# A change to a kernel

A Trainium2 kernel in Tile. Each change is traced through the code before it is run; then its result is given, and at the end why.

## The inputs

From the reference program:

~~~python
D_MODEL = 1024
BATCH = 1
SEQ = 2048
DEPTH = 1
GRID_W = 64
CTX_LEN = 256
HG_DK = 128
HG_HEADS = (D_MODEL // 2) // HG_DK
HG_DV = (D_MODEL // 2) // HG_HEADS
HG_WIDTH = HG_HEADS * HG_DV
RET_HEADS = 4
RET_DK = (D_MODEL // 2) // RET_HEADS
RET_DV = RET_DK
RET_WIDTH = RET_HEADS * RET_DV
MIX_WIDTH = HG_WIDTH + RET_WIDTH
CHUNK = 64
D_FF = ((8 * D_MODEL // 3 + 127) // 128) * 128
CONV_W = 3
ROPE_THETA = 10000.0
EPS = 1e-6
IN_SIZES = (HG_HEADS * HG_DK, HG_WIDTH, HG_HEADS * HG_DK, HG_HEADS * HG_DK, HG_WIDTH,
            RET_HEADS * RET_DK, RET_HEADS * RET_DK, RET_WIDTH, RET_WIDTH)
IN_WIDTH = sum(IN_SIZES)
IN_OFFSETS = tuple(sum(IN_SIZES[:i + 1]) for i in range(len(IN_SIZES) - 1))
kernel_name = 'hymba_hgrn2_retention_convffn_dit_block'
_drawn_inputs = setup_inputs
def setup_inputs(seed: int = 0) -> dict:
    key = jax.random.key(seed)
    ks = jax.random.split(key, 19)
    f32 = jnp.float32
    def nrm(k, shape, s):
        return jax.random.normal(k, shape, f32) * s
    x = nrm(ks[0], (BATCH, SEQ, D_MODEL), 1.0)
    c = nrm(ks[1], (BATCH, D_MODEL), 1.0)
    ctx = nrm(ks[2], (BATCH, CTX_LEN, D_MODEL), 1.0)
    c_ctx = nrm(ks[3], (D_MODEL,), 1.0)
    w_mod = nrm(ks[4], (DEPTH, D_MODEL, 6 * D_MODEL), 0.5 * D_MODEL ** -0.5)
    b_mod = nrm(ks[5], (DEPTH, 6 * D_MODEL), 0.02)
    norm1_g = 1.0 + nrm(ks[6], (DEPTH, D_MODEL), 0.02)
    w_in = nrm(ks[7], (DEPTH, D_MODEL, IN_WIDTH), D_MODEL ** -0.5)
    hgrn_lb = nrm(ks[8], (2, DEPTH + 1, HG_HEADS * HG_DK), 0.1)
    hgrn_norm_g = 1.0 + nrm(ks[9], (DEPTH, HG_WIDTH), 0.02)
    base = jnp.log(2.0 ** (5.0 + jnp.arange(RET_HEADS, dtype=f32)) - 1.0)
    ret_decay = base + nrm(ks[10], (DEPTH, 2, RET_HEADS), 0.01)
    ret_norm_g = 1.0 + nrm(ks[11], (DEPTH, RET_WIDTH), 0.02)
    w_out = nrm(ks[12], (DEPTH, MIX_WIDTH, D_MODEL), MIX_WIDTH ** -0.5)
    norm2_g = 1.0 + nrm(ks[13], (DEPTH, D_MODEL), 0.02)
    w_up = nrm(ks[14], (DEPTH, D_MODEL, 2 * D_FF), D_MODEL ** -0.5)
    conv_w = nrm(ks[15], (DEPTH, CONV_W, D_FF), CONV_W ** -0.5)
    conv_b = nrm(ks[16], (DEPTH, D_FF), 0.01)
    w_down = nrm(ks[17], (DEPTH, D_FF, D_MODEL), D_FF ** -0.5)
    final_g = 1.0 + nrm(ks[18], (D_MODEL,), 0.02)
    return {'x': x, 'c': c, 'ctx': ctx, 'c_ctx': c_ctx, 'w_mod': w_mod, 'b_mod': b_mod,
            'norm1_g': norm1_g, 'w_in': w_in, 'hgrn_lb': hgrn_lb, 'hgrn_norm_g': hgrn_norm_g,
            'ret_decay': ret_decay, 'ret_norm_g': ret_norm_g, 'w_out': w_out, 'norm2_g': norm2_g,
            'w_up': w_up, 'conv_w': conv_w, 'conv_b': conv_b, 'w_down': w_down, 'final_g': final_g}
def setup_inputs(seed=0):
    import zlib
    import numpy as np
    out = dict(_drawn_inputs(seed))
    spreads = {}
    factors = {'ctx': 3.39,
     'c_ctx': 3.307,
     'norm1_g': 5.401,
     'hgrn_lb': 3.385,
     'hgrn_norm_g': 8.0,
     'ret_norm_g': 8.0,
     'norm2_g': 8.0,
     'conv_b': 8.0,
     'final_g': 2.899}
    for name, (base, spread) in spreads.items():
        noise = np.random.default_rng([zlib.crc32(name.encode()), seed]).standard_normal(out[name].shape)
        drawn = base * np.exp(spread * noise) if base else spread * noise
        out[name] = __import__('jax').numpy.asarray(drawn.astype(out[name].dtype))
    for name, factor in factors.items():
        out[name] = (out[name] * factor).astype(out[name].dtype)
    return out
~~~

## The kernel

This version passes the check below. Parts that the changes do not touch are left out, as marked.

~~~python
from contextlib import ExitStack, nullcontext
from itertools import chain, islice
import numpy as np
import concourse.bass as bass
import concourse.tile as tile
from concourse import mybir
F32 = mybir.dt.float32
F16 = mybir.dt.float16
BF16 = mybir.dt.bfloat16
I32 = mybir.dt.int32
U8 = mybir.dt.uint8
AF = mybir.ActivationFunctionType
ALU = mybir.AluOpType
PSUM = bass.MemoryType.PSUM
P = 128
SEQ = 2048
D = 1024
KT = D // P
G = 512
NG = SEQ // G
CT = 256
NH = 4
FF = 2816
NF = FF // P
NJ = NF // 2
NIN = 4608
EPS = 1e-6
WR = 2
KL = 4
B = 32
LEVELS = (1, 2, 4, 8, 16, 32, 64)
PAIRED = (2, 8)
V_N1, V_N2, V_LB, V_HN, V_RN, V_BM = 0, 8, 16, 32, 36, 40
NV = 88
KEPT = ("K0", "K1", "Q0", "Q1", "FG", "KTt", "ou0")
BANKS = dict(pj=3, sc=2, tu=3)
BUFS = dict(z=14, vg=7, q=4, wr=2, xs=3, Kl=KL, A=2, gate=NG + 1)
H = G // 2
RING = 10
SEQUENCE = 0, 1, 5, 6, 4, 3, 2
HALVES = np.arange(P).reshape(2, 2, 32).transpose(1, 0, 2).reshape(P)
def view(t, off, dims):
    return bass.AP(t.tensor, t.offset + off, [t.ap[0]] + dims)
class Kern:
    def __init__(self, ctx, tc, I, out, dbg=None):
        self.ctx, self.tc, self.nc, self.I, self.out = ctx, tc, tc.nc, I, out
# ... lines 47 to 62 left out
    def rstd_v(self, ssq, n, count):
# ... lines 64 to 68 left out
        for _ in range(3):
# ... lines 70 to 73 left out
    def ps(self, tag, shape, name):
        return self.psum.tile(shape, F32, tag=tag, bufs=BANKS[tag], name=name)
    def mm3(self, ps, lhs, rhs, start, stop):
        mm = self.nc.tensor.matmul
        mm(ps, lhs(0), rhs(0), start=start, stop=False, skip_group_check=True)
        mm(ps, lhs(0), rhs(1), start=False, stop=False, skip_group_check=True)
        mm(ps, lhs(1), rhs(0), start=False, stop=stop, skip_group_check=True)
# ... lines 81 to 92 left out
    def allsum(self, cols, tag="tu"):
        o = self.ps(tag, [P, 1], "allsum")
        n = cols.shape[-1]
        for i in range(n):
            self.nc.tensor.matmul(o, self.onesq, cols[:, i:i + 1], start=i == 0, stop=i == n - 1, skip_group_check=True)
        return o
    def allsum16(self, cols, tag):
        both = self.wp.tile([P, 1], BF16, tag="both", bufs=2, name="both")
        self.nc.vector.tensor_tensor(both, cols[:, 0:1], cols[:, 1:2], ALU.add)
        o = self.ps(tag, [P, 1], "allsum")
        self.nc.tensor.matmul(o, view(self.onesb, 0, [[0, P]]), both, start=True, stop=True, skip_group_check=True)
        return o
    def allmax(self, col, tag="tu"):
        row = self.ps(tag, [1, P], "row")
        self.nc.tensor.matmul(row, col, self.ident, start=True, stop=True, skip_group_check=True)
# ... lines 108 to 110 left out
        self.nc.tensor.matmul(o, view(self.ones[0:1], 0, [[0, P]]), m, start=True, stop=True, skip_group_check=True)
        return o
    def setup(self):
        nc, tc, ctx, I = self.nc, self.tc, self.ctx, self.I
        self.psum = ctx.enter_context(tc.tile_pool(name="psum", bufs=1, space=PSUM))
        self.cp = cp = ctx.enter_context(tc.tile_pool(name="const", bufs=1))
        self.wp = ctx.enter_context(tc.tile_pool(name="weights", bufs=1))
# ... lines 118 to 121 left out
        self.actd = [[dp.tile([P, NJ, 2, G], F16, name=f"actd{m}{t}") for t in range(2)] for m in range(7)]
        self.wdd = {m: dp.tile([P, NJ, G], F32, name=f"wdd{m}") for m in (3, 4, 5, 6)}
        self.wod = [dp.tile([P, 2, 2, 512], F16, name=f"wod{k}") for k in range(KT)]
        self.mixctx = ExitStack()
        self.mp = self.mixctx.enter_context(tc.tile_pool(name="mix", bufs=1))
        self.ep = ep = self.mixctx.enter_context(tc.tile_pool(name="early", bufs=1, side="right"))
        self.hxd = [[dp.tile([P, 4, 2, H], F16, name=f"hxd{g}{m}") for m in range(7)] for g in range(NG)]
        self.hc = [ep.tile([P, 4, 2, P], F16, name=f"hc{m}") for m in range(7)]
        self.X = {}
        self.ident = cp.tile([P, P], F32, name="ident")
        self.masks = ep.tile([P, 5 * B], U8, name="masks")
# ... lines 133 to 136 left out
        self.onesq = view(self.ones, 0, [[0, P]])
# ... lines 138 to 142 left out
        self.ssqB = cp.tile([P, NH, NG], F32, name="ssqB")
# ... lines 144 to 146 left out
        self.silb = self.mp.tile([P, KT, B], F32, tag="Tb", bufs=1, name="silb")
        nc.vector.memset(self.silb, 0.0)
        self.sel = ep.tile([P, 2], F32, name="sel")
        mp = self.mp
        sc = mp.tile([2 * KT, P], F32, tag="Kl", bufs=KL, name="s_c")
        q = nc.gpsimd
        nc.scalar.dma_start(sc[0:8], I["c"].rearrange("o (a p) -> (o a) p", p=P))
        nc.scalar.dma_start(sc[8:16], I["c_ctx"].rearrange("(a p) -> a p", p=P))
# ... lines 155 to 157 left out
        s2 = mp.tile([NV, P], F32, tag="Kl", bufs=KL, name="s2")
# ... lines 159 to 165 left out
        s1 = mp.tile([4 * NF, P], F32, tag="Kl", bufs=KL, name="s1")
# ... lines 167 to 169 left out
        nc.tensor.transpose(p0[:, :16], sc, self.ident[:16, :16])
        cc = p0[:, :16].rearrange("p (d k) -> p k d", d=2)
        si = self.silb[:, :, :2]
        nc.scalar.activation(si, cc, AF.Sigmoid)
        nc.vector.tensor_tensor(si, si, cc, ALU.mult)
        nc.vector.tensor_copy(self.silc, self.silb[:, :, 0])
        nc.vector.tensor_reduce(self.sel, view(self.ident, 0, [[1, 2], [B, P // B]]), mybir.AxisListType.X, ALU.add)
        self.smalls = s2, s1
    def small_vectors(self):
# ... lines 179 to 186 left out
        mf = self.mp.tile([P, 5 * B], F32, tag="Kl", bufs=KL, name="mf")
        nc.gpsimd.dma_start(mf, self.I["masks"])
        nc.vector.tensor_copy(self.masks, mf)
    def lower_bounds(self):
        nc = self.nc
        a = view(self.sv, V_LB, [[8, 2], [1, 4]])
        b = view(self.sv, V_LB + 4, [[8, 2], [1, 4]])
        tmp = self.mp.tile([P, 24], F32, tag="Ta", bufs=1, name="tmp")
        m = tmp[:, 0:8].rearrange("p (d h) -> p d h", d=2)
        e = tmp[:, 8:24].rearrange("p (s d h) -> p s d h", s=2, d=2)
        nc.vector.tensor_tensor(m, a, b, ALU.max)
        nc.vector.tensor_tensor(e[:, 0], a, m, ALU.subtract)
        nc.vector.tensor_tensor(e[:, 1], b, m, ALU.subtract)
        nc.scalar.activation(e, e, AF.Exp)
        nc.scalar.activation(self.wp.tile([P, 1], F32, tag="rk", bufs=2, name="table"), e[:, 0, 0, 0:1], AF.Sigmoid)
        nc.vector.tensor_tensor(m, e[:, 0], e[:, 1], ALU.add)
# ... lines 203 to 217 stand in the diff
            self.moded = nc.tensor.matmul(ps[:, j, :nr], rows[:, j * P:(j + 1) * P], sel, start=True, stop=True, skip_group_check=True)
        o = self.modT[:, :nr, 4 * j4:4 * j4 + 4].rearrange("p d j -> p j d")
        bm = view(self.sv, V_BM + 4 * j4, [[1, 4], [0, nr]])
        nc.vector.tensor_tensor(o, ps[:, :, :nr], bm, ALU.add)
    def mod_loads(self):
        nc = self.nc
        self.items0[0][0]()
        self.wm = {}
        for j4, places in ((2, ("hx",) * 4), (3, ("hx",) * 4), (0, KEPT[:4]), (1, ("FG", "KTt", "ou0", "ou1"))):
            self.wm[j4] = []
            for k, tag in zip(range(0, KT, 2), places):
                w = self.slot_tile([P, 2, 512], F32, tag, "wm")
                nc.sync.dma_start(w, self.I["w_mod"][j4, :, k:k + 2])
                self.wm[j4] += [w[:, i] for i in range(2)]
            if j4 == 2:
                self.items0[4][0]()
                self.items0[5][0]()
                place = [h.rearrange("p k a t -> p (k a t)").bitcast(F32) for h in self.hc]
                place.append(self.slot_tile([P, G], F32, "qs", "x3"))
                self.x3 = self.load_rows(NG - 1, place)
    def mod_first(self, j4):
        nc = self.nc
# ... lines 240 to 246 stand in the diff
        wsrc = self.I["w_mod"][j4]
        st = {}
        def item(k0):
            def load():
                st[k0] = w = [self.slot_tile([P, 512], F32, "q", "wm") for _ in range(2)]
                for kk in range(2):
                    nc.sync.dma_start(w[kk], wsrc[:, k0 + kk])
            def comp():
                if k0 == 0:
                    st["acc"] = self.slot_tile([P, 512], F32, "FG", "macc")
                acc, w = st["acc"], st[k0]
                with self.tc.issue_after(self.mark.ins):
# ... lines 259 to 264 left out
                if k0 + 2 == KT:
                    self.mod_rows(acc, 1, j4)
            return load, comp
        return [item(k0) for k0 in range(0, KT, 2)]
    def tick(self, n=2):
        later = []
        for comp, *rest in self.loaded:
            comp()
            if rest:
                later.append(rest)
        now, self.todo = self.todo[:n], self.todo[n:]
        for load, *comps in now:
            if load:
                load()
            later.append(comps)
        self.loaded = later
    def slot_tile(self, shape, dt, tag, name):
        if tag == "hx":
            return self.ep.tile(shape, dt, tag=tag, bufs=RING, name=name)
        pool = self.wp if tag in ("z", "vg", "q", "wr") else self.kp if tag in KEPT else self.fp if tag[0] in "xy" else self.mp
        return pool.tile(shape, dt, tag=tag, bufs=BUFS.get(tag, 1), name=name)
    def modulation(self, cpool, pool, gain, sc, sh, dqcol, room=1.0):
        nc = self.nc
        n = gain.shape[-1]
        shp = list(sc.shape)
        A = cpool.tile(shp, F32, name=f"A{dqcol}")
        B = cpool.tile(shp, F32, name=f"B{dqcol}")
        U = pool.tile(shp, F32, tag="ra", bufs=4, name="modu")
        nc.vector.tensor_scalar(U, sc, 1.0, None, ALU.add)
# ... lines 294 to 297 left out
        for i, (v, n) in enumerate(((U, 2.0 * D), (sh, 2.0))):
# ... lines 299 to 306 left out
        s, i = self.pow2(self.wp, (self.allmax if dqcol else self.allsum)(q[:, 0:1]), 1, "w")
        nc.vector.tensor_copy(self.dqx[:, dqcol:dqcol + 1], i)
        self.plain = U, sh, s
        nc.vector.tensor_scalar(A, U, s, None, ALU.mult)
        nc.vector.tensor_scalar(B, sh, s, None, ALU.mult)
        return A, B, None
    def load_rows(self, g, place):
        src = self.I["ctx"][0] if g is None else self.I["x"][0, g * G:(g + 1) * G]
        xn = [place[2 * i:2 * i + 2] for i in range(len(place) // 2)]
        for i, x in enumerate(xn):
# ... lines 317 to 336 stand in the diff
        for i in range(nt):
            for h in range(2):
                if h:
                    nc.scalar.activation(xn[i][h], xn[i][h], AF.Copy, scale=r[:, i:i + 1])
                else:
                    nc.vector.tensor_scalar(xn[i][h], xn[i][h], r[:, i:i + 1], None, ALU.mult)
        return xn
    def transposed(self, xn, k, bank):
        tp = self.ps(bank, [P, G], "tp")
        for i, x in enumerate(xn):
            self.nc.tensor.transpose(tp[:, i * P:(i + 1) * P], x[k // 4][:, k % 4 * P:(k % 4 + 1) * P], self.ident)
        return tp[:, :len(xn) * P]
    def first_blocks(self, g, xn, places, bank, plain=False):
        nc = self.nc
        n = len(xn) * P // 2
        which = int(g is None)
        X = self.hc if g is None else [None] * 7
        if g is not None:
            self.X[g] = X
        def pair(m, u, v):
            if X[m] is None:
                X[m] = self.slot_tile([P, 4, 2, H], F16, "hx", "hx")
            o = X[m][:, u]
            if plain:
                cast = nc.scalar.activation(o[:, :, 0], v, AF.Copy, scale=s)
                self.tail = nc.vector.scalar_tensor_tensor(o[:, :, 1], v, s, o[:, :, 0], ALU.mult, ALU.subtract), cast
            else:
                cast = nc.scalar.copy(o[:, :, 0], v)
                self.tail = nc.vector.tensor_tensor(o[:, :, 1], v, o[:, :, 0], ALU.subtract), cast
            if u.stop == 4 and g is not None:
                nc.sync.dma_start(self.hxd[g][m], X[m])
        sub = lambda o, x, y: nc.vector.tensor_tensor(o, x, y, ALU.subtract)
        A, B, s = self.plain if plain else self.mod1
        late, b = [], []
        for k0 in (0, 2):
            f = [places[k0 + r]() for r in range(2)]
            units = [(slice(k0, k0 + 2), f)] if len(f[0]) == len(f[1]) == 1 else [(slice(k0 + i, k0 + i + 1), []) for i in range(2)]
            for i in range(2):
                k = k0 + i
# ... lines 376 to 382 stand in the diff
                        nc.vector.tensor_scalar(at[r], tp, ka, kb, ALU.mult, ALU.add)
                    else:
                        nc.scalar.activation(at[r], tp, AF.Identity, bias=kb, scale=ka)
                if len(units) == 2 or i:
                    u = units[i if len(units) == 2 else 0][0]
                    both = [v[0][:, :, :2 * n] for v in f] if len(units) == 1 else [view(v, 0, [[0, 1], [1, 2 * n]]) for v in at]
                    b.append((u, [both[r][:, :, c * n:(c + 1) * n] for r in range(2) for c in range(2)]))
                    for r in range(2):
                        late.append((r, u, both[r][:, :, :n]))
                        if not plain:
                            pair(*late.pop())
# ... lines 394 to 421 left out
    def places(self, tags, name, parts=1):
        def piece(tag, size, i, st):
            if not st:
                st.append(self.slot_tile([P, size], F32, tag, name))
# ... lines 426 to 432 left out
    def with_blocks(self, proj, blocks):
        for j in range(18):
            next(proj)
            if j in (5, 6, 7, 8, 9) or j > 11:
                next(blocks, None)
            yield
        yield from chain(proj, blocks)
    def features(self, h, g, ms=SEQUENCE):
        if g in self.X:
            return self.X.pop(g)
        X = [None] * 7
        for m in ms:
            X[m] = self.slot_tile([P, 4, 2, H], F16, "hx", "hx")
# ... lines 446 to 467 left out
    def unit(self, mm, shape, banks, temps, evac, lin=(None, None), first=False):
        nc = self.nc
        add = nc.vector.tensor_tensor
        if first:
            u, t4, tb = temps
            p0 = self.ps(banks[0], shape, "p0")
            mm(p0, 0, True)
            nc.scalar.copy(u, p0)
            yield
            mm(p0, 1, False)
# ... lines 478 to 480 left out
            mm(p4, 4, True)
            nc.scalar.copy(t4, p4)
            yield
            mm(p4, 2, False)
            yield
            p5 = self.ps(banks[0], shape, "p5")
            mm(p5, 5, True)
# ... lines 488 to 492 left out
            mm(p6, 6, True)
            nc.scalar.copy(tb, p6)
            add(tb, tb, t4, ALU.add)
            yield
            mm(p6, 3, False)
# ... lines 498 to 503 left out
        def kept(o, ps, f):
            if lin[f] is None:
                nc.scalar.copy(o, ps)
# ... lines 507 to 510 left out
        mm(pa, 0, True)
# ... lines 512 to 514 left out
        mm(pb, 1, True)
        evac(0, 0, pb, s0)
        yield
        mm(pa, 5, False)
# ... lines 519 to 521 left out
        mm(pc, 6, True)
        kept(s6, pc, 1)
        yield
        mm(pa, 4, False)
        evac(1, 1, pa, s6)
        yield
        mm(pc, 3, False)
        evac(1, 0, pc, su)
        yield
        mm(pa, 2, False)
# ... lines 532 to 543 left out
    def head_unit(self, mm, shape, evac, lin=(None, None), first=False):
# ... lines 545 to 551 left out
    def fm(self, W, X, n):
        def mm(ps, m, start, stop=True, w=None):
# ... lines 554 to 557 left out
    def tm(self, W, X, n):
        def mm(ps, m, start, stop=True, w=None):
# ... lines 560 to 571 left out
        pa = self.ps("pj", shape, "pa")
# ... lines 573 to 575 left out
        pb = self.ps("pj", shape, "pb")
# ... lines 577 to 584 left out
    def pair_blocks(self, raws, W, s, neg, eng):
        nc = self.nc
        def emit(m, v):
            sc = neg if m == 3 else s
            nc.scalar.activation(W[m][:, 0], v, AF.Copy, scale=sc)
            nc.vector.scalar_tensor_tensor(W[m][:, 1], v, sc, W[m][:, 0], ALU.mult, ALU.subtract)
        blocks = [r[:, 4 * c:4 * c + 4] for r in raws for c in range(2)]
        yield from self.left_blocks(blocks, emit, eng.tensor_tensor)
# ... lines 593 to 603 left out
    def head_weights(self, h):
# ... lines 605 to 614 left out
        for nm, tag, cols in want:
            raws, st = [], {}
            own = dict(q=("ou2",), vg=("hx", "hx")) if h == 0 else {}
            def load(cols=cols, raws=raws, tags=own.get(nm, ("wr", "wr"))):
                for c, tag in zip(cols, tags):
                    raws.append(self.slot_tile([P, KT, P], F32, tag, "raw"))
                    nc.sync.dma_start(raws[-1], src[c // P])
            def start(nm=nm, tag=tag, raws=raws, st=st):
                n = len(raws)
                w = [self.slot_tile([P, 2, 4, P], F16, tag, "w_" + nm) for _ in range(7 if n == 2 else 2)]
                ssq = self.kp.tile([P, n], F32, tag=f"ssqw{n}", bufs=2, name="ssqw")
                for i, r in enumerate(raws):
                    junk = w[5 + i if n == 2 else 1].rearrange("p a k t -> p (a k t)")
                    nc.scalar.activation(junk, r.rearrange("p k t -> p (k t)"), AF.Square, scale=4.0 if n == 2 else 1.0,
                                         accum_out=ssq[:, i:i + 1])
# ... lines 630 to 642 left out
            items.append((load, start))
# ... lines 644 to 649 left out
    def decay_gates(self, FG, X, h, n, W, first=False):
# ... lines 651 to 654 left out
        yield from self.head_unit(*self.fm(w, X, n // 2), evac, first=first)
# ... lines 656 to 662 left out
    def hg_context(self, pool, h, W, st):
        nc = self.nc
        n = CT
        FG = self.slot_tile([P, 2 * 2 * CT], F32, "KTt", "cFG")
        T = FG[:, :2 * n].rearrange("p (d t) -> p d t", d=2)
        yield from self.decay_gates(T, self.hc, h, n, W)
        KK = pool.tile([P, 2, n], F32, tag="A", bufs=2, name="cKK")
        nc.vector.tensor_scalar(KK, T, -1.0, 1.0, ALU.mult, ALU.add)
        w, dq = W["vg"]
        V = pool.tile([P, 2, P], F32, tag="Kl", bufs=KL, name="cV")
# ... lines 673 to 675 left out
        for lv in LEVELS:
            nb = n // (2 * lv)
            for d, ko, to in ((0, 0, 1), (1, lv, 0)):
                kv = view(KK, d * n + ko, [[2 * lv, nb], [1, lv]])
                tv = view(T, d * (n // lv) + to, [[2, nb], [0, lv]])
                nc.vector.tensor_tensor(kv, kv, tv, ALU.mult)
            T = self.totals(T, Tc if lv == 64 else FG[:, o:o + n // lv].rearrange("p (d t) -> p d t", d=2))
            o += n // lv
# ... lines 684 to 688 left out
        KTt = pool.tile([P, 2, 2, P], F32, tag="Kl", bufs=KL, name="cKT")
        nc.scalar.copy(KTt, kp)
        yield
        up = self.ps("tu", [P, 2, 2, P], "cup")
        for d in range(2):
            for c in range(2):
                nc.tensor.matmul(up[:, d, c], KTt[:, d, c], V[:, c], start=True, stop=True, skip_group_check=True)
        self.context_states(pool, st, lambda d, c: up[:, d, c], lambda d, c: Tc[:, d, c:c + 1])
        yield
    def context_states(self, pool, st, up, dec):
        nc = self.nc
        for d, order in ((0, (0, 1)), (1, (1, 0))):
            s0 = pool.tile([P, P], F32, tag=f"S{d}", bufs=3 - d, name="cs0")
            s1 = pool.tile([P, P], F32, tag=f"S{d}", bufs=3 - d, name="cs1")
            nc.scalar.copy(s0, up(d, order[0]))
            nc.vector.scalar_tensor_tensor(s1, s0, dec(d, order[1]), up(d, order[1]), ALU.mult, ALU.add)
            st["Sf" if d == 0 else "Sb"] = s1
    def gate_tile(self):
        return self.mp.tile([P, G], F32, tag="gate", bufs=NG + 1, name="gate")
    def hg_proj(self, pool, h, g, W, pr, cur, first=False):
        nc = self.nc
        X = self.features(h, g)
        FG = self.slot_tile([P, 2, G], F32, "FG", "FG")
        yield from self.decay_gates(FG, X, h, G, W, first)
        qs = pool.tile([P, G], F32, tag="qs", bufs=1, name="qs")
        w, dq = W["q"]
        yield from self.single(*self.fm(w, X, H), dq, lambda half: qs[:, half * H:(half + 1) * H])
        K, Q = self.kq_tiles()
        nc.vector.tensor_scalar(K, FG, -1.0, 1.0, ALU.mult, ALU.add)
        for d in range(2):
            nc.vector.tensor_tensor(Q[:, d], qs, FG[:, 1 - d], ALU.mult)
        ks = pool.tile([P, G], F32, tag="Kl", bufs=KL, name="ks")
        nc.vector.tensor_tensor(ks, K[:, 0], K[:, 1], ALU.add)
        V = pool.tile([P, 4, P], F32, tag="V", bufs=2, name="V")
        gate = self.gate_tile().rearrange("p (c t) -> p c t", t=P)
        w, dq = W["vg"]
        def evac(f, half, c, s):
            cs = slice(2 * half, 2 * half + 2)
# ... lines 727 to 729 left out
                self.scaled(V[:, cs], c, s, dq)
        yield from self.head_unit(*self.tm(w, X, H), evac, (dq, None), first)
        pr.update(FG=FG, K=K, Q=Q, qs=qs, ks=ks, V=V, gate=gate)
    def hg_sweep1(self, pool, h, g, slot, pr, st):
        nc = self.nc
        FG, K, Q, qs, ks, V, gate = (pr[n] for n in ("FG", "K", "Q", "qs", "ks", "V", "gate"))
        A = pool.tile([P, 4, P], F32, tag="A", bufs=2, name="A")
        Ad = pool.tile([P, 4, B], F32, tag="Ad", bufs=1, name="Ad")
        blocks = [(c, slice(j, j + B), c * P + j) for c in range(4) for j in range(0, P, B)]
        half = lambda t, lv, o, n: view(t, o, [[2 * lv, n // (2 * lv)], [G + lv, 2], [1, lv]])
        T = FG
        T128 = pool.tile([P, 2, 4], F32, tag=f"T128_{slot}", bufs=1, name="T128")
        score, due = [(ks, lambda o: qs[:, o:o + B], None)], []
        for li, lv in enumerate(LEVELS):
            nb = G // (2 * lv)
            near = 2 * lv <= B
            if near:
                Kl = pool.tile([P, G], F32, tag="Kl", bufs=KL, name="Kl")
                nc.scalar.copy(Kl.rearrange("p (b two i) -> p b two i", two=2, i=lv), half(K, lv, 0, G))
                if lv in PAIRED:
                    Ql = pool.tile([P, G], F32, tag="Kl", bufs=KL, name="Ql")
                    nc.scalar.copy(Ql.rearrange("p (b two i) -> p b two i", two=2, i=lv), half(Q, lv, 0, G))
                    score.append((Kl, lambda o, Ql=Ql: Ql[:, o:o + B], li))
# ... lines 753 to 762 stand in the diff
                with self.tc.high_priority():
                    for c in range(4):
                        for j in range(P // lv):
                            o, q = c * P + j * lv, c * P + (j ^ 1) * lv
                            nc.tensor.matmul(sc[j * lv:(j + 1) * lv, c], K[:, j % 2, o:o + lv], Q[:, 1 - j % 2, q:q + lv],
                                             start=True, stop=True, skip_group_check=True)
            if li == 0:
                nc.scalar.copy(Ad, due.pop(0)[0])
                yield
            kv = view(K, 0, [[G + lv, 2], [2 * lv, nb], [1, lv]])
            nc.vector.tensor_tensor(kv, kv, view(T, 1, [[G // lv - 1, 2], [2, nb], [0, lv]]), ALU.mult)
            Tl = T
            T = self.totals(T, T128 if lv == 64 else
                            pool.tile([P, 2, nb], F32, tag="Ta" if lv in (1, 4, 16) else "Tb", bufs=1, name="T2"))
            qv = view(Q, 0, [[G + lv, 2], [2 * lv, nb], [1, lv]])
            nc.vector.tensor_tensor(qv, qv, view(Tl, G // lv + 1, [[-G // lv - 1, 2], [2, nb], [0, lv]]), ALU.mult)
            if near:
                for v, m in due:
                    nc.vector.copy_predicated(Ad, view(self.masks, m * B, [[0, 4], [1, B]]), v)
                due = []
            else:
                for j in range(P // lv):
                    nc.scalar.copy(A[j * lv:(j + 1) * lv, :, (j ^ 1) * lv:((j ^ 1) + 1) * lv], sc[j * lv:(j + 1) * lv])
                if lv == B:
                    for _, js, o in blocks[:P // B]:
                        nc.scalar.copy(A[js, :, o:o + B], Ad[js])
            yield
        KTt = self.slot_tile([P, 2, 4, P], F32, "KTt", "KTt")
        for d in range(2):
            kp = self.ps("tu", [P, 4, P], "kp")
            for c in range(4):
                nc.tensor.transpose(kp[:, c], K[:, d, c * P:(c + 1) * P], self.ident)
            nc.scalar.copy(KTt[:, d], kp)
        yield
        uf = self.ps("tu", [P, 4, P], "uf")
        for c in range(4):
            nc.tensor.matmul(uf[:, c], KTt[:, 0, c], V[:, c], start=True, stop=True, skip_group_check=True)
        ou, qf = self.slot_tiles(slot)
        Uf = ou[:, 1].rearrange("p (c t) -> p c t", t=P)
        nc.scalar.copy(Uf, uf)
        nc.scalar.copy(qf, Q[:, 1])
        ub = self.ps("tu", [P, 4, P], "ub")
        for c in range(4):
            nc.tensor.matmul(ub[:, c], KTt[:, 1, c], V[:, c], start=True, stop=True, skip_group_check=True)
        yield
        op = self.ps("sc", [P, 4, P], "op")
        Sb = st["Sb"]
        for i, c in enumerate((3, 2, 1, 0)):
            nc.tensor.matmul(op[:, c], A[:, c], V[:, c], start=(i == 0), stop=False, skip_group_check=True)
            nc.tensor.matmul(op[:, c], Q[:, 0, c * P:(c + 1) * P], Sb, start=False, stop=(i == 3), skip_group_check=True)
# ... lines 813 to 818 left out
        nc.scalar.copy(opart, op)
        st["grp"][g] = dict(qf=qf, Uf=Uf, T128=T128, op=opart, gate=gate)
    def slot_tiles(self, slot):
        return (self.slot_tile([P, 2, G], F32, f"ou{slot}", "ou"),
                self.mp.tile([P, G], F32, tag=f"qf{slot}", bufs=1, name="qf"))
    def fwd_state(self, pool, st, r, tag):
# ... lines 825 to 827 left out
        for c in range(4):
            nc.tensor.matmul(o2[:, c], r["qf"][:, c * P:(c + 1) * P], Sf, start=True, stop=True, skip_group_check=True)
# ... lines 830 to 834 left out
    def head_out(self, pool, o, scr):
        nc = self.nc
        ssq = pool.tile([P, 4], F32, tag="ossq", bufs=2, name="ossq")
        for c in range(4):
            nc.scalar.activation(scr, o[:, c], AF.Square, accum_out=ssq[:, c:c + 1])
# ... lines 840 to 846 left out
    def hg_sweep2(self, pool, h, g, st):
# ... lines 848 to 853 left out
        r["rs"] = self.head_out(pool, o, r["qf"][:, :P])
    def hg_sweep2b(self, pool, h, g, st):
        nc = self.nc
        r = st["grp"][g]
        nc.vector.tensor_tensor(r["op"], r["op"], view(r["rs"], 0, [[1, 4], [0, P]]), ALU.mult)
        tp = self.head_transpose(r["op"])
        m = r["qf"] if h < NH - 1 else pool.tile([P, G], F32, tag="Kl", bufs=KL, name="m")
        nc.scalar.copy(m, tp.rearrange("p c t -> p (c t)"))
        nc.scalar.dma_start(self.mixd[h][:, g * G:(g + 1) * G], m)
    def weave(self, main, filler, n_main, n_fill):
        done = 0
        for j, _ in enumerate(main):
# ... lines 866 to 869 left out
        for _ in filler or ():
            pass
    def step(self, h, i, W, cur, prev, pr):
        pool = self.mp
        g = NG - 1 - i
        slot = i if h % 2 == 0 else NG - 1 - i
# ... lines 876 to 889 left out
        if prev is not None:
            (self.hg_sweep2b if hgp else self.ret_sweep2b)(pool, (h - 1) % NH, i, prev)
        yield from main
        if h or i:
            self.tick(self.n_tick)
    def heads(self):
        nc, pool = self.nc, self.mp
        W, items = self.W0, self.items0
        for _, comp in items[:4]:
# ... lines 899 to 913 stand in the diff
                                    self.modT[:, :, 0:8], 0, 1.3)
        for _ in self.first_blocks(NG - 1, self.x3, self.temps(("K0", "ou0", "Q0", "ou1")), "pj", True):
            pass
        for w, dq in W.values():
            nc.vector.tensor_tensor(dq, dq, self.dqx[:, 0:1], ALU.mult)
        prev, items = None, []
        cur = dict(grp={}, sg={})
        pr = {}
        first = self.hg_proj(pool, 0, NG - 1, W, pr, cur, True)
        zq = ("z",) * 7 + ("q",)
        rows = lambda g, tags: self.norm_rows(g, self.load_rows(g, [p() for p in self.places(tags, f"x{g}")]), self.tail)
        x2 = rows(2, zq)
        for _ in self.with_blocks(first, self.first_blocks(2, x2, self.temps(("KTt", "ou3", "ou0", "ou1")), "tu")):
            pass
        Wn = W
        for s in range(4 * 2 * NH):
            h, i = divmod(s, NG)
            hn, inn = divmod(s + 1, NG)
            if i == 0:
# ... lines 933 to 937 left out
                elif h < 2 * NH - 2:
# ... lines 939 to 941 left out
                    while pairs or mods:
                        items += (pairs.pop(0) if pairs else [none] * 2) + (mods[:2] or [none] * 2)
# ... lines 944 to 955 left out
            if i == NG - 1:
# ... lines 957 to 960 left out
            blocks = None
            if s == 0:
                for _ in self.first_blocks(None, self.norm_rows(None, xc), self.temps(("A", "A", "Ta", "Kl"), G), "tu"):
                    pass
                blocks = self.first_blocks(1, rows(1, zq), self.temps(("ou1", "ou2", ("qf1", "qf2"), "ou3")), "pj")
            if s == 1:
                blocks = self.first_blocks(0, rows(0, zq), self.temps(("ou2", "ou3", ("qf2", "qf3"), ("gate", "gate"))), "pj")
# ... lines 968 to 971 left out
            if hn < 2 * NH:
                filler = (self.hg_proj if hn < NH else self.ret_proj)(pool, hn % NH, NG - 1 - inn, Wn if inn == 0 else W, prn, nxt, *((True,) if blocks else ()))
                if blocks:
                    filler = self.with_blocks(filler, blocks)
# ... lines 976 to 980 left out
            if i == NG - 1:
                prev, W, cur = cur, Wn, nxt
        self.x0 = []
        first = self.out_steps(0, self.x0)
        for i in range(NG):
# ... lines 986 to 992 left out
            else:
# ... lines 994 to 999 left out
                filler, n = islice(first, 3), 3
            self.weave(self.step(2 * NH, i, None, None, prev, None), filler, 3, n)
        self.first = first
    def ret_consts(self):
        nc, I = self.nc, self.I
        pool = cp = self.ep
        q = nc.sync
        tmp = self.mp.tile([P, 44], F32, tag="Tb", bufs=1, name="tmp")
# ... lines 1008 to 1027 left out
        ramp = self.mp.tile([P, 4, P], F32, tag="Kl", bufs=KL, name="ramp")
# ... lines 1029 to 1031 left out
        e = self.mp.tile([P, 2, P], F32, tag="Kl", bufs=KL, name="re")
# ... lines 1033 to 1040 left out
    def ret_increments(self, h, kT, V, Kt):
# ... lines 1042 to 1050 left out
        for c0 in range(0, n, 2):
            up = self.ps("tu", [P, 2, 2, P], "rup")
            for c in range(2):
                for d in range(2):
                    nc.tensor.matmul(up[:, c, d], Kt[:, d, c0 + c], V[:, c0 + c], start=True, stop=True, skip_group_check=True)
            ups.append(up)
        yield
        return ups
    def ret_context(self, pool, h, W, st):
        nc = self.nc
        t = pool.tile([P, 2 * CT], F32, tag="qs", bufs=1, name="rckv")
# ... lines 1062 to 1066 left out
        (up,) = yield from self.ret_increments(h, kT, V, pool.tile([P, 2, 2, P], F32, tag="Kl", bufs=KL, name="rcK"))
        self.context_states(pool, st, lambda d, c: up[:, c, d], lambda d, c: self.cd[:, d, h:h + 1])
        yield
    def silu_bound(self, h, g, gate):
        junk = self.mp.tile([P, G], F16, tag="cb", bufs=2, name="junk")
        self.nc.scalar.activation(junk, gate.rearrange("p c t -> p (c t)"), AF.Square, accum_out=self.ssqB[:, h, g:g + 1])
    def ret_gate(self, h, g, W, cur):
        nc = self.nc
        w, dq = W["g"]
        X = self.features(NH + h, g, (0, 4, 2, 1))
# ... lines 1077 to 1080 left out
    def ret_proj(self, pool, h, g, W, pr, cur):
        nc = self.nc
        X = self.features(NH + h, g)
        qk, pt = self.kq_tiles()
        cos = pool.tile([P, G], F32, tag="Ta", bufs=1, name="cos")
        sin = pool.tile([P, G], F32, tag="Kl", bufs=KL, name="sin")
# ... lines 1087 to 1098 left out
        V = pool.tile([P, 4, P], F32, tag="V", bufs=2, name="rV")
# ... lines 1100 to 1119 left out
    def ret_sweep1(self, pool, h, g, slot, pr, st):
        nc = self.nc
        qk, V = pr["qk"], pr["V"]
        sc = self.ps("sc", [P, 4, P], "rsc")
# ... lines 1124 to 1126 left out
        A = pool.tile([P, 4, P], F32, tag="A", bufs=2, name="rA")
# ... lines 1128 to 1136 left out
        op = self.ps("sc", [P, 4, P], "rop")
# ... lines 1138 to 1142 left out
        ob = self.ps("sc", [P, 4, P], "rob")
# ... lines 1144 to 1166 left out
        m = pool.tile([P, G], F32, tag="Kl", bufs=KL, name="m")
# ... lines 1168 to 1171 left out
        for half in range(2):
# ... lines 1173 to 1179 left out
        nc, I = self.nc, self.I
# ... lines 1181 to 1187 left out
                raws[k] = self.wp.tile([P, D], F32, tag="wr", bufs=WR, name="wor")
# ... lines 1189 to 1221 left out
    def mixed_scales(self, g):
# ... lines 1223 to 1227 left out
        mm = pool.tile([P, 2], F32, tag="tap", bufs=2, name="mm")
# ... lines 1229 to 1236 left out
        if g == 1:
            mp = [None] * 2 + [self.slot_tile([P, 1, 2, G], F16, "vg", "mp") for k in range(2, KT)]
        else:
            tags = ((f"K{1 - o}", f"Q{1 - o}", f"K{o}", f"Q{o}"), (), ("y7", "y8"), ("y9", "y10"))[g]
            mp = [self.slot_tile([P, KT // len(tags), 2, G], F16, t, "mp") for t in tags]
# ... lines 1242 to 1244 left out
    def mixed_some(self, g, parts):
        nc = self.nc
        dst, _, smk, mp = self.mixp[g]
# ... lines 1248 to 1250 left out
        for ks in parts:
            f = self.wp.tile([P, len(ks), G], F32, tag="wr", bufs=WR, name="mxf")
# ... lines 1253 to 1264 left out
    def out_steps(self, g, x1):
        nc, I, wo = self.nc, self.I, self.wo
        mp, io = self.mixp[g][:2]
# ... lines 1268 to 1277 left out
                pp = self.ps("pj", [P, 512], "opp")
# ... lines 1279 to 1293 left out
        for _ in self.out_steps(g, x1):
            pass
        return x1
    def modulated(self, f, k, xn):
        A2, B2, _ = self.mod2
# ... lines 1299 to 1302 left out
    def second_norm_a(self, t, xa):
        place = (2, 4, 0, 3, 1, 5, 6) if t == 0 else (11, 12, 9, 8, 10, 7, 13)
        X = self.feats[t] = [None] * 7
        for m in (5, 3, 0, 1):
            X[m] = self.slot_tile([P, 4, 2, G], F16, f"y{place[m]}", "feat")
        self.held = [X[m].rearrange("p k a t -> p k (a t)").bitcast(F32) for m in (5, 3)]
# ... lines 1309 to 1314 left out
    def second_norm_b(self, t, xb):
        nc = self.nc
        X = self.feats[t]
# ... lines 1318 to 1341 left out
    def out_proj(self):
# ... lines 1343 to 1345 left out
        for _ in self.first:
# ... lines 1347 to 1351 left out
        for _ in self.second_norm_b(0, x1):
# ... lines 1353 to 1360 left out
        x3 = self.out_product(3)
# ... lines 1362 to 1386 left out
        self.rows = {}
# ... lines 1388 to 1392 left out
            r = self.slot_tile([P, KT, P], F32, "wr", "wur")
# ... lines 1394 to 1402 left out
        col = self.ps("sc", [P, 2], "col")
# ... lines 1404 to 1428 left out
    def down_blocks(self, j):
# ... lines 1430 to 1437 left out
        junk = self.slot_tile([P, G], F16, "vg", "st")
# ... lines 1439 to 1451 left out
    def ffn_unit(self, W, X, evac, odd):
# ... lines 1453 to 1458 left out
        mm, shape = self.fm(W, X, G)
# ... lines 1460 to 1496 left out
    def act_pairs(self, j, t, act):
# ... lines 1498 to 1504 left out
        blocks = [act[f][:, c * G:c * G + G] for c in range(2) for f in range(2)]
# ... lines 1506 to 1580 left out
    def act_load(self, m, t, n):
        src = self.actd[m][t]
        X = []
# ... lines 1584 to 1589 left out
    def ffn_down(self):
        nc, I, kp = self.nc, self.I, self.kp
# ... lines 1592 to 1606 left out
        C = {}
# ... lines 1608 to 1630 left out
        def finish(a, t, i, half, pd=None):
# ... lines 1632 to 1651 left out
        for s, (n, m, t) in enumerate(loads):
# ... lines 1653 to 1662 left out
            for i in range(4):
                pd = self.ps(("pj", "tu")[i % 2], [P, G], "pd")
                for j in range(NJ):
                    self.mm3(pd, lambda q: x(j, q, i), lambda q: w(j, q), j == 0, j == NJ - 1)
                A = lambda half: C["A", t, i, half]
                B = lambda half: C["B", t, i, half]
# ... lines 1669 to 1706 left out
def _consts():
    s = np.arange(P)
    masks = []
    for h in LEVELS:
        same = (s[:, None] // (2 * h)) == (s[None, :] // (2 * h))
# ... lines 1712 to 1714 left out
    masks = np.concatenate(masks, 1)
# ... lines 1716 to 1726 left out
    at = np.where((HALVES < 64)[:, None], ang[HALVES][:, tok // 64], ang[HALVES][:, tok % 64])
# ... lines 1728 to 1735 left out
    arrays, I = {}, {}
# ... lines 1737 to 1741 left out
    tiles = lambda w, n: np.ascontiguousarray(w[0].reshape(KT, P, -1, n).transpose(2, 1, 0, 3))
# ... lines 1743 to 1747 left out
        I[name] = nc.dram_tensor(f"in_{name}_dram", a.shape, mybir.dt.from_np(a.dtype), kind="ExternalInput").ap()
# ... lines 1749 to 1753 left out
~~~

## The check

Each version is built for the chip and then run in the instruction-level simulator with its race detector on. The run must end, and the outputs must be finite and agree with the reference within bounds. A version can fail by a data race, a semaphore race, a deadlock, NaN or inf, wrong values, a read of memory that it has not written, or a refusal by the build. The simulator fills memory that was never written with NaN and refuses most reads of bytes that still belong to an earlier tile. Tile gives a tile its slot at its first write; tiles of one tag take their slots in the order in which the code first writes them, while other ready work may be reordered; a deadlock over slots is found when the kernel is built. The race detector takes semaphore waits and drains, with what follows from them, as order. Queue order serves between TensorE's matmuls and transposes, except in the row-tile case below; on another engine it does not order a compute instruction's write after an earlier compute instruction's read, whatever the distance. It also counts as data races, when nothing orders them, two engines on one PSUM bank and 32-partition quadrant, reads included; two matmuls from different row tiles of one tiling mode into one bank and quadrant; and two Pool instructions in which different Q7 cores both read or both write the same 16 partitions, the cores being counted from each operand's start partition. A wait on an engine's compute instruction covers its earlier compute instructions. Most reads of SBUF or PSUM bytes last written under another tensor's name are refused, padding included.

## Change 1, to the kernel above

~~~diff
--- before.py
+++ after.py
@@ -203,15 +203,12 @@
         nc.vector.reciprocal(m, m)
         nc.vector.tensor_tensor(self.lb, e[:, 0], m, ALU.mult)
         nc.vector.tensor_scalar(self.omlb, self.lb, -1.0, 1.0, ALU.mult, ALU.add)
+    def mod_copy(self, rows, copy):
+        rs = self.mp.tile([P, 512], F32, tag="Kl", bufs=KL, name="modrow")
+        copy(rs, rows)
+        return rs
     def mod_rows(self, rows, nr, j4):
         nc = self.nc
-        if nr == 2:
-            rs = self.mp.tile([P, 512], F32, tag="Kl", bufs=KL, name="modrow")
-            if j4:
-                nc.scalar.copy(rs, rows)
-            else:
-                nc.vector.tensor_copy(rs, rows)
-            rows = rs
         ps = self.ps("tu", [P, 4, 2], "modt_ps")
         for j in range(4):
             sel = self.sel if nr == 2 else self.ones
@@ -240,7 +237,7 @@
         ps = self.ps("sc", [P, 512], "mod_ps")
         for k, w in enumerate(self.wm[j4]):
             q = k % 4 * B
-            nc.tensor.matmul(ps[q:q + B], self.silb[:, k], w, start=k < 4, stop=k >= 4, skip_group_check=True)
+            self.rowed = nc.tensor.matmul(ps[q:q + B], self.silb[:, k], w, start=k < 4, stop=k >= 4, skip_group_check=True)
         return ps
     def mod_later(self, j4):
         nc = self.nc
@@ -317,20 +314,22 @@
             for h in range(2):
                 self.nc.sync.dma_start(x[h], src[i * P:(i + 1) * P, h * 512:h * 512 + 512])
         return xn
-    def norm_rows(self, g, xn, behind=None):
+    def norm_rows(self, g, xn, behind=None, both=False):
         nc = self.nc
         nt = len(xn)
         if g == NG - 1:
             self.junk = self.mp.tile([P, 512], F16, tag="qf3", bufs=1, name="junk")
+        if both:
+            junk = self.mp.tile([P, 512], F16, tag="Ta", bufs=1, name="junk")
         sq = self.mp.tile([P, 4, 2], F32, tag="sq8", bufs=2, name="sq8")
         for i in range(nt):
             for h in range(2):
-                on_act = True
+                on_act = not both or h
                 with self.tc.issue_after(behind[on_act].ins) if behind else nullcontext():
                     if on_act:
                         nc.scalar.activation(self.junk, xn[i][h], AF.Square, accum_out=sq[:, i, h:h + 1])
                     else:
-                        nc.vector.scalar_tensor_tensor(self.junk, xn[i][h], 1.0, xn[i][h], ALU.mult, ALU.mult, accum_out=sq[:, i, h:h + 1])
+                        nc.vector.scalar_tensor_tensor(junk, xn[i][h], 1.0, xn[i][h], ALU.mult, ALU.mult, accum_out=sq[:, i, h:h + 1])
         ssq = self.mp.tile([P, 4], F32, tag="ssq", bufs=2, name="ssq")
         nc.vector.tensor_tensor(ssq[:, :nt], sq[:, :nt, 0], sq[:, :nt, 1], ALU.add)
         r = self.rstd(self.mp, ssq[:, :nt], nt, D)
@@ -376,7 +375,7 @@
                 at = [(v[0][:, i] if len(v) == 1 else v[i])[:, :2 * n] for v in f]
                 for r in range(2):
                     kk = k + 4 * r
-                    with self.tc.issue_after(self.moded.ins) if plain and k + r > 1 else nullcontext():
+                    with self.tc.issue_after((self.moded if k + r > 1 else self.rowed).ins) if plain else nullcontext():
                         tp = self.transposed(xn, kk, bank)
                     ka, kb = (v[:, which, kk:kk + 1] for v in (A, B))
                     if r and (g is None or plain and i):
@@ -753,10 +752,13 @@
                 else:
                     score.append((Kl, lambda o, lv=lv: half(Q, lv, o, B), li))
                     sc = self.ps("sc", [P, len(score), 4, B], "sc")
+                    lead = None
                     with self.tc.high_priority():
-                        for n, (k, q, _) in enumerate(score):
+                        for n, (k, q, _) in reversed(list(enumerate(score))):
                             for c, js, o in blocks:
-                                nc.tensor.matmul(sc[js, n, c], k[:, o:o + B], q(o), start=True, stop=True, skip_group_check=True)
+                                with self.tc.issue_after(lead.ins) if lead else nullcontext():
+                                    mm = nc.tensor.matmul(sc[js, n, c], k[:, o:o + B], q(o), start=True, stop=True, skip_group_check=True)
+                                lead = lead or mm
                     due, score = [(sc[:, n], m) for n, (_, _, m) in enumerate(score)], []
             else:
                 sc = self.ps("sc", [P, 4, lv], "sf")
@@ -899,15 +901,15 @@
             comp()
         r2 = self.mod_first(2)
         self.small_vectors()
-        self.mod_rows(r2, 2, 2)
+        self.mod_rows(self.mod_copy(r2, nc.scalar.copy), 2, 2)
         self.lower_bounds()
+        self.norm_rows(NG - 1, self.x3, None, True)
         for _, comp in items[4:]:
             comp()
-        self.norm_rows(NG - 1, self.x3)
-        self.mod_rows(self.mod_first(3), 2, 3)
-        rows = [self.mod_first(j) for j in range(2)]
-        for j in range(2):
-            self.mod_rows(rows[j], 2, j)
+        rows = [self.mod_copy(self.mod_first(j), nc.vector.tensor_copy if j == 0 else nc.scalar.copy) for j in (3, 0, 1)]
+        with self.tc.issue_after(self.rowed.ins):
+            for j, r in zip((3, 0, 1), rows):
+                self.mod_rows(r, 2, j)
         place = [self.gate_tile() for _ in range(4)]
         xc = self.load_rows(None, place)
         self.mod1 = self.modulation(self.ep, pool, view(self.sv, V_N1, [[0, 2], [1, 8]]), self.modT[:, :, 8:16],
~~~

### Trace

1. Hunks in order.
 - `mod_copy` is split out of `mod_rows`. It uses tag "Kl" (4 slots), [P,512] F32, and reads an "sc" bank.
 - `mod_first` stores its last matmul in `self.rowed`.
 - `norm_rows` gains `both`. It adds a second scratch tile in tag "Ta" (1 slot, F16 [P,512]) and sends the h=0 squares to VectorE.
 - `first_blocks` with `plain`: transposes with k+r ≤ 1 now follow `rowed`; the others follow `moded` as before.
 - `hg_sweep1`: the score matmuls run in reversed n, each behind the first one, `lead`.
 - `heads`: the row copies come at once for j = 3, 0, 1, `mod_rows` follows behind `rowed`, and `norm_rows` for x3 moves ahead of `items[4:]`.

2. `mod_copy`, operands. `copy(rs, rows)` is `nc.scalar.copy` or `nc.vector.tensor_copy`, F32 PSUM to F32 SBUF, which both engines may do. Is every byte of `rows` written? `mod_first` runs k = 0..7 with q = 0, 32, 64, 96, 0, 32, 64, 96. All 128 partitions × 512 columns receive start at k<4 and stop at k≥4. Each quadrant gets its own start, and the clear is per bank and quadrant, so the four groups do not disturb one another. `silb` was zeroed by the memset, so its 32 columns are defined.

3. Other callers of `mod_rows`. `mod_later` calls `self.mod_rows(acc, 1, j4)`. The removed block applied only to nr == 2, so that path is unchanged. The visible nr == 2 calls both pass a copied SBUF tile.

4. Do three live row copies exhaust "Kl" or "sc"? Visible order in "Kl": s_c, s2, s1, mf, row2, row3, row0, row1. With four slots, row2 takes one of the first four, and row3, row0 and row1 need three more. `mf` is free after `tensor_copy(self.masks, mf)` and s_c after its transpose. The last reads of s2 and s1 are in lines left out. Suppose both were still held: row3 and row0 would take the two others, and row1 would need row3's readers, which are the `mod_rows` matmuls behind `rowed`. Does `rowed` need row1? No. It needs the "sc" bank that copy 3 frees and the `wm[1]` weights. The chain is acyclic: copy 3, mod_first(1), the mod_rows(3) matmuls, then row1.

5. "sc" has two banks and the order is r2, 3, 0, 1. mod_first(0) needs r2's copy and mod_first(1) needs row 3's copy. Neither copy waits for a matmul behind `rowed`, so the edge closes no loop.

6. The edge `issue_after(self.rowed.ins)` acts only on TensorE instructions inside the three `mod_rows`. The "tu" tiles there are drained by `tensor_tensor(o, ps, bm)` on VectorE, with no edge back. Columns of `modT` for j4 = 3, 0, 1 are 12–15, 0–3 and 4–7, disjoint and each written before `modulation` reads them.

7. `norm_rows(NG - 1, self.x3, None, True)`. Here i = 0..3. h=0 gives `on_act = not True or 0` = 0, VectorE into `junk`; h=1 gives 1, ScalarE into `self.junk`. `behind` is None, so `behind[on_act]` is not indexed. With both=False, `on_act` is True on every trip, so the local `junk` is never looked up and `behind[True]` picks the cast as before.

8. Is the newly live VectorE instruction legal? `scalar_tensor_tensor(junk, x, 1.0, x, mult, mult, accum_out=sq[...])` has two SBUF inputs at the same start partition, an immediate scalar, an F16 scratch output and an F32 accumulator column. An accumulator output is an ordinary form, the same start quadrant avoids the hang condition of the Trainium skill's VectorE page, and the sum is kept in F32. Squares of standard normal rows stay far below the F16 range. The result is sum of x², equal to the ScalarE form apart from rounding. The eight `sq` columns are all written: four by each engine, disjoint.

9. "Ta" with one slot: its holder is `tmp` of `lower_bounds`. Its readers end at `tensor_tensor(self.lb, e[:, 0], m)`, traced before `junk`. Both activations on `e` are also earlier, and none needs anything from `norm_rows`. Size: 1024 B against 2048 B for `cos` or the first `T2` in the same tag, so nothing grows. The next "Ta" tile waits for the last VectorE square.

10. Can the move ahead of `items[4:]` hang on the sync queue? The x3 loads are traced behind the loads of `items0[4]` and `items0[5]`. If one of those needs a "wr" slot freed by a later comp, the squares are simply not ready while that comp is. The norm allocates no weight tag in the shown lines, so the comp does not wait for the norm. The body of `rstd` is left out; its earlier call had the same arguments. x3 itself lies in `hc` and "qs", written by the loads under those tiles before the squares.

11. `first_blocks`: the choice `moded if k + r > 1 else rowed` is evaluated when traced, so `rowed` is mod_first(1)'s last matmul and `moded` is mod_rows(1)'s. The three early transposes fill the three "pj" banks, and their evacuation needs A and B from `modulation`. `modulation` uses "tu" and its matmuls are traced earlier without an edge to the transposes. No loop arises.

12. `hg_sweep1`, level 1: score = [(ks, qs), (Kl1, Q)], sc is [P,2,4,32] = 1024 B, one bank. Now n=1 comes first, then n=0; `lead` is the n=1, c=0, j=0 matmul. Destinations `sc[js, n, c]` are distinct 32-column pieces, each start=True and stop=True. A later start clears bits and not data, so no piece is lost by the reversal. All contract over 128 partitions, so only column tiles differ. `due` is still built in forward order, so masks match; `due.pop(0)` is still the ks/qs piece.

13. Middle trip, levels 2 and 4: score = [(Kl2, Ql2), (Kl4, Q)]. Previously Kl2 and Ql2 could be released before Kl4 existed; now their matmuls sit behind `lead`, which reads Kl4. Can Kl4 be starved? The holders at that time are Kl2, Ql2 and at most a next `ks` kept for the next step, which leaves the fourth slot; old ks and Kl1 are freed by level 1's matmuls. With a context, cV and cKT come before Kl2 and are freed by the `cup` matmuls, which do not need Kl4. `sin` and `m` are drained by work that does not need Kl4. Levels 8 and 16 repeat the pattern with Kl8, Ql8, Kl16. The first writes keep code order.

14. The reads of Q through `half(Q, lv, o, B)` are all traced before `tensor_tensor(qv, qv, ...)` of the same level, so Tile still orders that write after every score matmul that reads Q. The lambdas bind `lv` and `Ql` as defaults, and the reused loop names k, q, n are not read later in the level.

15. Weighing. No value, byte or operand rule is broken in the printed lines. The riskiest new access is the VectorE square into "Ta", closed by the disjoint `sq[:, i, h:h + 1]` columns and the earlier last read of `tmp`. The riskiest ordering is `lead` on "Kl", closed by the fourth slot at Kl4. Some doubt stays with filler lines left out. The forecast is a pass.

Verdict before the run: it passes the check (chance of passing: 83 in 100).

### Result

The version passed the check.

## Why change 1 passed

A near version deadlocked:

~~~text
DeadlockException: Deadlock detected!
Tile raw_3078 (needed by I-3079, InstDMACopy from kernel.py::621) is waiting for a slot of tag 'wr' of pool 'weights' (bufs=2); all of that tag's slots are held by raw_2323, raw_2325.
Tile T2_1834 (needed by I-1835, InstTensorTensor from kernel.py::661) is waiting for a slot of tag 'Ta' of pool 'mix' (bufs=1); all of that tag's slots are held by T2_1257.
Tile cKT_1686 (needed by I-1687, InstTensorCopy from kernel.py::690) is waiting for a slot of tag 'Kl' of pool 'mix' (bufs=4); all of that tag's slots are held by Kl_1252, Ql_1254, cV_1436, ks_893.
[cut]
~~~

From that version to this one (the hunks that bear on the fault; 5 others are left out):

~~~diff
--- before.py
+++ after.py
@@ -30,5 +30,5 @@
 B = 32
 LEVELS = (1, 2, 4, 8, 16, 32, 64)
-TOGETHER = (2, 8, 32, 64)
+PAIRED = (2, 8)
 V_N1, V_N2, V_LB, V_HN, V_RN, V_BM = 0, 8, 16, 32, 36, 40
 NV = 88
@@ -740,29 +739,37 @@
         T = FG
         T128 = pool.tile([P, 2, 4], F32, tag=f"T128_{slot}", bufs=1, name="T128")
-        score = [[(js, c, ks[:, o:o + B], qs[:, o:o + B]) for c, js, o in blocks]]
-        first = 0
+        score, due = [(ks, lambda o: qs[:, o:o + B], None)], []
         for li, lv in enumerate(LEVELS):
             nb = G // (2 * lv)
-            if 2 * lv <= B:
+            near = 2 * lv <= B
+            if near:
                 Kl = pool.tile([P, G], F32, tag="Kl", bufs=KL, name="Kl")
                 nc.scalar.copy(Kl.rearrange("p (b two i) -> p b two i", two=2, i=lv), half(K, lv, 0, G))
-                if lv in TOGETHER:
-                    score.append([(js, c, Kl[:, o:o + B], half(Q, lv, o, B)) for c, js, o in blocks])
-                else:
+                if lv in PAIRED:
                     Ql = pool.tile([P, G], F32, tag="Kl", bufs=KL, name="Ql")
                     nc.scalar.copy(Ql.rearrange("p (b two i) -> p b two i", two=2, i=lv), half(Q, lv, 0, G))
-                    score.append([(js, c, Kl[:, o:o + B], Ql[:, o:o + B]) for c, js, o in blocks])
+                    score.append((Kl, lambda o, Ql=Ql: Ql[:, o:o + B], li))
+                else:
+                    score.append((Kl, lambda o, lv=lv: half(Q, lv, o, B), li))
+                    sc = self.ps("sc", [P, len(score), 4, B], "sc")
+                    lead = None
+                    with self.tc.high_priority():
+                        for n, (k, q, _) in reversed(list(enumerate(score))):
+                            for c, js, o in blocks:
+                                with self.tc.issue_after(lead.ins) if lead else nullcontext():
+                                    mm = nc.tensor.matmul(sc[js, n, c], k[:, o:o + B], q(o), start=True, stop=True, skip_group_check=True)
+                                lead = lead or mm
+                    due, score = [(sc[:, n], m) for n, (_, _, m) in enumerate(score)], []
             else:
-                at = [(c * P + j * lv, c * P + (j ^ 1) * lv, j, c) for c in range(4) for j in range(P // lv)]
-                score.append([(slice(j * lv, j * lv + lv), c, K[:, j % 2, o:o + lv], Q[:, 1 - j % 2, q:q + lv]) for o, q, j, c in at])
-            if lv in TOGETHER:
-                sc = self.ps("sc", [P, len(score), 4, max(lv, B)], "sc")
-                lead = None
+                sc = self.ps("sc", [P, 4, lv], "sf")
                 with self.tc.high_priority():
-                    for n, mms in reversed(list(enumerate(score))):
-                        for js, c, k, q in mms:
-                            with self.tc.issue_after(lead.ins) if lead else nullcontext():
-                                mm = nc.tensor.matmul(sc[js, n, c], k, q, start=True, stop=True, skip_group_check=True)
-                            lead = lead or mm
+                    for c in range(4):
+                        for j in range(P // lv):
+                            o, q = c * P + j * lv, c * P + (j ^ 1) * lv
+                            nc.tensor.matmul(sc[j * lv:(j + 1) * lv, c], K[:, j % 2, o:o + lv], Q[:, 1 - j % 2, q:q + lv],
+                                             start=True, stop=True, skip_group_check=True)
+            if li == 0:
+                nc.scalar.copy(Ad, due.pop(0)[0])
+                yield
             kv = view(K, 0, [[G + lv, 2], [2 * lv, nb], [1, lv]])
             nc.vector.tensor_tensor(kv, kv, view(T, 1, [[G // lv - 1, 2], [2, nb], [0, lv]]), ALU.mult)
@@ -772,21 +779,15 @@
             qv = view(Q, 0, [[G + lv, 2], [2 * lv, nb], [1, lv]])
             nc.vector.tensor_tensor(qv, qv, view(Tl, G // lv + 1, [[-G // lv - 1, 2], [2, nb], [0, lv]]), ALU.mult)
-            if lv in TOGETHER:
-                for n, m in enumerate(range(first, li + 1), len(score) - 1 - li + first):
-                    w = LEVELS[m]
-                    if n and not m:
-                        nc.scalar.copy(Ad, sc[:, 0])
-                    if 2 * w <= B:
-                        nc.vector.copy_predicated(Ad, view(self.masks, m * B, [[0, 4], [1, B]]), sc[:, n])
-                    else:
-                        for j in range(P // w):
-                            nc.scalar.copy(A[j * w:(j + 1) * w, :, (j ^ 1) * w:((j ^ 1) + 1) * w], sc[j * w:(j + 1) * w, n])
-                    if 2 * w == B:
-                        for _, js, o in blocks[:P // B]:
-                            nc.scalar.copy(A[js, :, o:o + B], Ad[js])
-                score, first = [], li + 1
+            if near:
+                for v, m in due:
+                    nc.vector.copy_predicated(Ad, view(self.masks, m * B, [[0, 4], [1, B]]), v)
+                due = []
+            else:
+                for j in range(P // lv):
+                    nc.scalar.copy(A[j * lv:(j + 1) * lv, :, (j ^ 1) * lv:((j ^ 1) + 1) * lv], sc[j * lv:(j + 1) * lv])
+                if lv == B:
+                    for _, js, o in blocks[:P // B]:
+                        nc.scalar.copy(A[js, :, o:o + B], Ad[js])
             yield
-            if li == 0:
-                yield
         KTt = self.slot_tile([P, 2, 4, P], F32, "KTt", "KTt")
         for d in range(2):
~~~

The riskiest place is the edge `issue_after(lead.ins)`. With `reversed`, the other matmuls of a near-level score group wait for one that reads the newest `Kl`, so the older operands keep their "Kl" slots (4 in all) until that tile exists.

The passing version keeps this small. `if lv in PAIRED` with `(2, 8)` makes level 1 score at once, freeing `ks` and its `Kl` before the `yield` after `nc.scalar.copy(Ad, due.pop(0)[0])`. Of the sweep's own "Kl" tiles, only a `Kl`/`Ql` pair then waits across a yield. `cV` and `cKT` are first written before level 2's pair, and the `cup` matmuls free both.

The near version used `TOGETHER = (2, 8, 32, 64)`. Level 1 only appended, with a `Ql` of its own, and the scoring stood at level 2, past the yields where the filler runs. `ks_893`, `Kl_1252` and `Ql_1254` (likely level 1's) were held, `cV_1436` took the fourth slot, and `cKT_1686` found none. Likely level 2's `Kl` stands behind `cKT`, so `lead` never runs and nothing is freed. `T2_1834` waiting on `T2_1257` in 'Ta' fits level 4 stuck behind level 1. The 'wr' entry is probably downstream; the message is cut.

The deciding rule comes from the check's text and the message: a tag's tiles are first written in code order, and a slot frees only after its readers.

The trace in hindsight. Step 13 decided it: it named `lead` on "Kl" as the risk and found that "old ks and Kl1 are freed by level 1's matmuls", the fact that separates this version from the near one. Step 4 rested on the left-out last reads of s2 and s1, step 10 on the left-out body of `rstd`, and step 13 on unprinted filler lines. The pass settles these for the build and the simulator; chip behaviour is not run.

To carry over. When an ordering edge makes older score matmuls wait for one that reads a newer tile of the same tag, count the tiles held across each yield, plus those the woven filler writes first, against the tag's slots.
